# A change to a kernel

A Trainium2 kernel in raw Bass. Each change is traced through the code before it is run; then its result is given, and at the end why.

## The inputs

From the reference program:

~~~python
D_MODEL = 2048
BATCH = 1
SEQ = 256
DEPTH = 2
HEAD_DIM = 128
MIX_WIDTH = 2048
Q_BLOCK = 128
ROPE_THETA = 10000.0
EPS = 1e-6
MASKED = -1e30
FORCED = 1e9
NSA_HEADS = 8
NSA_KV_GROUPS = 2
NSA_CMP_LEN = 32
NSA_CMP_STRIDE = 16
NSA_CMP_HIDDEN = 256
NSA_SEL_LEN = 64
NSA_SEL_TOPN = 16
NSA_WINDOW = 512
DIFF_HEADS = 4
DIFF_QK_DIM = 64
DIFF_V_DIM = 128
DSA_HEADS = 12
DSA_KV_HEADS = 4
IDX_HEADS = 16
IDX_DIM = 64
DSA_TOPK_MAX = 256
MEM_HEADS = 4
MEM_LEN = 256
EVEN_SPLITS = (
    NSA_HEADS * HEAD_DIM,
    6 * NSA_KV_GROUPS * HEAD_DIM,
    NSA_HEADS * 3,
    NSA_HEADS * HEAD_DIM,
    DIFF_HEADS * 2 * DIFF_QK_DIM,
    DIFF_HEADS * 2 * DIFF_QK_DIM,
    DIFF_HEADS * DIFF_V_DIM,
    DIFF_HEADS * DIFF_V_DIM,
    MEM_HEADS * HEAD_DIM,
    MEM_HEADS * HEAD_DIM,
)
EVEN_IN = sum(EVEN_SPLITS)
ODD_IN = sum(ODD_SPLITS)
N_MIXERS = 2
N_ATTN_LAYERS = (DEPTH + N_MIXERS - 1) // N_MIXERS
N_RNN_LAYERS = DEPTH // N_MIXERS
GRID_W = 64
N_KV_HEADS = 4
CONV_W = 4
def setup_inputs(seed=0):
    out = dict(first_inputs(seed))
    for name, value in second_inputs(seed + 1).items():
        if name != "x":
            out[name + "_2"] = value
    return out
def setup_inputs(seed=0):
    import zlib
    import numpy as np
    out = dict(_drawn_inputs(seed))
    spreads = {}
    factors = {'mem_norm_gain': 8.0,
     'mem_qk_gain': 8.0,
     'nsa_qk_gain': 8.0,
     'diff_qk_gain': 4.472,
     'diff_lambda': 5.586,
     'diff_subln_gain': 4.977,
     'dsa_qk_gain': 8.0,
     'norm_mix_2': 3.554,
     'norm_ffn_2': 2.804,
     'attn_q_gain_2': 8.0,
     'attn_k_gain_2': 8.0,
     'rnn_b_a_2': 49.386,
     'rnn_b_i_2': 36.29,
     'rnn_conv_b_2': 3.407}
    for name, (base, spread) in spreads.items():
        noise = np.random.default_rng([zlib.crc32(name.encode()), seed]).standard_normal(out[name].shape)
        drawn = base * np.exp(spread * noise) if base else spread * noise
        out[name] = __import__('jax').numpy.asarray(drawn.astype(out[name].dtype))
    for name, factor in factors.items():
        out[name] = (out[name] * factor).astype(out[name].dtype)
    return out
~~~

## The kernel

This version passes the check below. Parts that the changes do not touch are left out, as marked.

~~~python
import math
from contextlib import ExitStack
import numpy as np
import concourse.bass as bass
import concourse.mybir as mybir
F32 = mybir.dt.float32
F32R = mybir.dt.float32r
BF16 = mybir.dt.bfloat16
ACT = mybir.ActivationFunctionType
ALU = mybir.AluOpType
AX = mybir.AxisListType.X
P = 128
T = 256
# ... lines 14 to 18 left out
DH = 128
NSA_H, NSA_G = 8, 2
NSA_R = NSA_H // NSA_G
DIFF_H, DIFF_D = 4, 64
# ... lines 23 to 26 left out
GQA_H, GQA_G = 16, 4
CMP_LEN, CMP_STRIDE, CMP_HID = 32, 16, 256
NCMP = (T - CMP_LEN) // CMP_STRIDE + 1
D_FF = 5632
FT = D_FF // P
CHUNK = 512
RAW = 4
# ... lines 34 to 38 left out
EVEN = dict(q=0, kc=1024, vc=1280, ks=1536, vs=1792, kw=2048, vw=2304, g=2560, z=2584,
            bq=3608, bk=4120, bv=4632, bz=5144, mq=5656, mz=6168)
# ... lines 41 to 54 left out
LAMBDA_INIT = 0.8 - 0.6 * math.exp(-0.3 * 0)
# ... lines 56 to 79 left out
    for half, tag in ((64, "128"), (32, "64")):
        put("cos" + tag, np.cos(angles(tok, half)))
        put("sin" + tag, np.sin(angles(tok, half)))
    last = np.zeros((64,), np.int64)
# ... lines 84 to 94 left out
class Signal:
    def __init__(self, ctx, nc, name, step=1):
        self.sem = ctx.enter_context(nc.semaphore(name))
        self.base = 0
        self.step = step
    def at(self, n):
        return (self.base + n) * self.step
    def advance(self, n):
        self.base += n
    def mark(self):
        return Mark(self.sem, self.base, self.step)
class Mark:
    def __init__(self, sem, base, step):
        self.sem, self.base, self.step = sem, base, step
    def at(self, n):
        return (self.base + n) * self.step
class Chain:
    def __init__(self, ctx, nc, name):
        self.sem = ctx.enter_context(nc.semaphore(name))
# ... lines 114 to 120 left out
def build(nc, i, out):
    ctx = ExitStack()
    with ctx:
# ... lines 124 to 128 left out
        def take(name, shape, dt=F32, offset=None):
# ... lines 130 to 157 left out
        e.CB, _ = take("causal_bf16", [P, P], BF16)
        e.IB, _ = take("ident_bf16", [P, P], BF16)
        e.NB, nb_off = take("topk_bias_bf16", [P, MT, T], BF16)
        e.LAM, _ = take("lambda", [P, 8])
# ... lines 162 to 184 left out
        e.turned = lambda q: e.PR[:, q % 2, (2048, 3608)[q // 2]:(2048, 3608)[q // 2] + 4 * T]
        e.PS = ctx.enter_context(nc.psum_tensor("psum", [P, 8, 512], F32))
# ... lines 187 to 198 left out
        e.s_hroot = Signal(ctx, nc, "s_hroot")
        e.s_hnorm = Signal(ctx, nc, "s_hnorm")
        e.s_roped = Signal(ctx, nc, "s_roped")
        e.s_turned = Signal(ctx, nc, "s_turned")
        e.s_quarterturned = Signal(ctx, nc, "s_quarterturned")
# ... lines 204 to 209 stand in the diff
        e.s_inverse = Signal(ctx, nc, "s_inverse")
        e.s_factor = Signal(ctx, nc, "s_factor")
        e.s_pturned = Signal(ctx, nc, "s_pturned")
        e.s_pcopied = Signal(ctx, nc, "s_pcopied")
        e.s_pv = Signal(ctx, nc, "s_pv")
# ... lines 215 to 226 left out
        e.s_first = Signal(ctx, nc, "s_first")
# ... lines 228 to 291 left out
        e.v_chain, e.a_chain, e.p_chain = (Chain(ctx, nc, f"s_{n}_chain") for n in ("vector", "scalar", "pool"))
# ... lines 293 to 297 left out
        flow.add(Gemm, evac="kv", prep=Summed(e, GC_MEM, [e.s_early] + [e.s_memt[b // 2] for b in range(1, 8)], STREAM), beside=Constants(e))
        even = Even(e)
        flow.add(Gemm, evac="proj", prep=Given(e, e.X[:], GC_NORM, e.s_x, [e.s_xt[b // 2] for b in range(8)], GIVEN_LEAD), post=even.heads, beside=even)
        flow.add(Gemm, evac="resid", prep=LateGated(e, even, [(EVEN["q"], EVEN["z"], 1024), (EVEN["bq"], EVEN["bz"], 512),
                                                              (EVEN["mq"], EVEN["mz"], 512)], MIXED_LEAD))
        odd = Odd(e)
        flow.add(Gemm, evac="proj", prep=Norm(e, e.X[:], GC_NORM + KT, lead=CHUNK_LEAD, quarters=(0, 1, 2)), post=odd.heads, beside=odd)
        flow.add(Gemm, evac="resid", prep=LateGated(e, odd, [(ODD["q"], ODD["z"], 1536), (ODD["mq"], ODD["mz"], 512)]))
        gqa = Gqa(e)
        flow.add(Gemm, evac="proj", prep=Norm(e, e.X[:], GC_MIX, lead=CHUNK_LEAD, quarters=(0, 1, 2)), post=gqa.heads, beside=gqa)
        proj = flow.stages[-1]
        flow.add(Gemm, evac="resid", prep=GqaTurn(e, gqa, proj), beside=GqaLate(gqa, proj.granules), order=LATE_QUARTER)
        flow.add(FfnUp, prep=Norm(e, e.X[:], GC_FFN, lead=CHUNK_LEAD, quarters=(0, 1, 2)))
        flow.add(FfnDown)
        rnn = Recurrent(e)
        flow.add(Gemm, evac="xy", prep=Norm(e, e.X[:], GC_MIX + KT, lead=HALF_LEAD), beside=rnn)
        flow.add(Gemm, evac="resid", prep=RnnTurn(e, rnn))
        flow.add(FfnUp, prep=Norm(e, e.X[:], GC_FFN + KT, lead=CHUNK_LEAD, quarters=(0, 1, 2)))
# ... lines 316 to 322 left out
        return dict(first=CHUNK, view=lambda c, q: v[:, q, :, bass.ds(c * CHUNK, CHUNK)])
    def chunked(w, chunks):
        v = w.rearrange("(q k p) n -> p q k n", p=P, k=4)
        return dict(first=chunks[0][1], chunks=chunks, view=lambda c, q: v[:, q, :, chunks[c][0]:chunks[c][0] + chunks[c][1]])
# ... lines 327 to 344 left out
def load(e, sp, g, dst, src, k=None):
    slot = k
# ... lines 347 to 349 left out
    sp.dma_start(dst, src).then_inc(e.s_load[slot].sem, 16)
# ... lines 351 to 357 left out
def arrived(e, eng, slot, rounds):
    eng.wait_ge(e.s_load[slot].sem, e.s_load[slot].at(rounds))
# ... lines 360 to 400 left out
class Stage:
# ... lines 402 to 413 left out
    def split_hi(self, act, j, slot, rounds, n=GRAN):
        e = self.e
        if not self.opening(j):
            act.wait_ge(self.load[slot].sem, self.load[slot].at(rounds))
        for b in range(2):
            if self.opening(j):
                self.prep.turn_hi(act, 0, (b,))
                if b == 0:
                    act.wait_ge(e.s_opening.sem, e.s_opening.at(1))
                    e.nc.scalar.activation(e.WH[0][:, 0:n // 4], e.RAW[0][:, 0:n // 4], ACT.Copy).then_inc(e.s_openhi.sem, 1)
                    act.wait_ge(e.s_opening_next.sem, e.s_opening_next.at(1))
                    e.nc.scalar.activation(e.WH[0][:, n // 4:n // 2], e.RAW[0][:, n // 4:n // 2], ACT.Copy).then_inc(self.hi.sem, 1)
# ... lines 426 to 430 left out
            e.nc.scalar.activation(e.WH[(2 * slot + b) % HL][:, 0:n // 2], e.RAW[slot][:, b * n // 2:(b + 1) * n // 2],
                                   ACT.Copy).then_inc(self.hi.sem, 1)
    def split_lo(self, dve, j, slot, n=GRAN, between=None):
# ... lines 434 to 458 left out
class Gemm(Stage):
    def __init__(self, e, prev, evac, prep=None, post=None, beside=None, order=()):
# ... lines 461 to 467 left out
        self.kind, self.post, self.last = evac, post, n - 1
# ... lines 469 to 474 left out
        self.evac = e.s_evac.mark()
# ... lines 476 to 483 left out
        at = 2 * ((self.first_bank + c) % 2)
# ... lines 485 to 489 left out
    def sync(self, sp):
        e = self.e
        for j, (c, q) in enumerate(self.order):
# ... lines 493 to 497 left out
            if self.opening(j):
                dst = e.RAW[0][:].rearrange("p (k n) -> p k n", n=w)
                for k, part in enumerate((e.s_opening, e.s_opening_next)):
                    sp.dma_start(dst[:, k:k + 1], self.view(c, q)[:, k:k + 1]).then_inc(part.sem, 16)
                self.prev.second(sp)
                sp.dma_start(dst[:, 2:4], self.view(c, q)[:, 2:4]).then_inc(e.s_load[0].sem, 16)
            elif not self.fetched(j):
                load(e, sp, self.g0 + j, e.RAW[j % 4][:, 0:4 * w].rearrange("p (k n) -> p k n", n=w), self.view(c, q), j % 4)
    def evacuate(self, eng, c):
# ... lines 507 to 509 left out
        if self.kind in ("proj", "xy", "kv"):
            if self.kind == "kv":
                dst = e.KV[:, c // 2][:, :, c % 2 * CHUNK:c % 2 * CHUNK + w]
            elif self.kind == "xy":
                dst = self.beside.tokens(c)
            else:
                dst = e.PR[:, :, x0:x0 + w]
# ... lines 517 to 584 left out
        for part in (self.prep, self.beside, self.post):
# ... lines 586 to 625 left out
class First(Stage):
# ... lines 627 to 631 left out
    def before_load(self, sp, j):
        e, i = self.e, self.e.i
        if j == 0:
            sp.dma_start(e.turned(0)[:, 0:2 * T], i["mem_turned"][:, 0:2 * T]).then_inc(e.s_early.sem, 16)
        if 0 < j < 4:
            sp.dma_start(e.turned(j), i["mem_turned"][:, 4 * j * T:4 * (j + 1) * T]).then_inc(e.s_memt[j].sem, 16)
        if j == 6:
            sp.dma_start(e.CT[:, P:CT_N], i["consts"][:, P:CT_N]).then_inc(e.s_const.sem, 16)
        if 8 <= j < 12:
# ... lines 641 to 645 left out
            sp.dma_start(e.turned(q), i["x_turned"][:, 4 * q * T:4 * (q + 1) * T]).then_inc(e.s_xt[q].sem, 16)
# ... lines 647 to 650 left out
    def second(self, sp):
        e = self.e
        sp.dma_start(e.turned(0)[:, 2 * T:4 * T], e.i["mem_turned"][:, 2 * T:4 * T]).then_inc(e.s_memt[0].sem, 16)
# ... lines 654 to 668 left out
class Constants:
# ... lines 670 to 685 left out
    def pool(self, pool):
# ... lines 687 to 691 left out
        for at, src in self.row_loads:
            pool.dma_start(e.G[:, at:at + src.shape[1]], src.to_broadcast([P, src.shape[1]])).then_inc(e.s_rows.sem, 16)
# ... lines 694 to 697 left out
    def scalar(self, act, s):
# ... lines 699 to 701 left out
        if s == self.LAMBDA:
            act.wait_ge(e.s_setup.sem, e.s_setup.at(1))
            nc.scalar.activation(e.LAM[:, 2:4], e.LAM[:, 0:2], ACT.Exp).then_inc(e.s_setup.sem, 1)
    def vector(self, dve, s):
        e, nc, ch = self.e, self.e.nc, self.e.v_chain
        if s == self.COPY:
# ... lines 708 to 711 left out
            ch(dve, nc.vector.tensor_copy(e.CB[:], e.CT[:, CT["causal"]:CT["causal"] + P]))
            ch(dve, nc.vector.tensor_copy(e.IB[:], e.CT[:, 0:P]))
            for at, n, f in ((GROW["mem"], DH, DH ** -0.5), (GROW["mem"] + 2 * DH, DH, DH ** -0.5),
                             (GROW["nsa"], DH, DH ** -0.5), (GROW["diff"], DIFF_D, DIFF_D ** -0.5),
                             (GROW["dsa"], DH, DH ** -0.5), (GROW["aq"], DH, DH ** -0.5),
                             (GROW["subln"], DH, 1.0 - LAMBDA_INIT)):
                ch(dve, nc.vector.tensor_scalar(e.G[:, at:at + n], e.G[:, at:at + n], float(f), None, ALU.mult))
            lam = e.G[:, GROW["lam"]:GROW["lam"] + 256].rearrange("p (a b d) -> p a b d", a=2, b=2)
            ch(dve, nc.vector.tensor_tensor(e.STAT[:, 0:128].rearrange("p (a d) -> p a d", a=2), lam[:, :, 0, :], lam[:, :, 1, :], ALU.mult))
            nc.vector.tensor_reduce(e.LAM[:, 0:2], e.STAT[:, 0:128].rearrange("p (a d) -> p a d", a=2), AX, ALU.add).then_inc(e.s_setup.sem, 1)
# ... lines 722 to 729 stand in the diff
        self.out, self.evac = e.s_out.mark(), prev.evac
        e.s_out.advance(4)
    def sync(self, sp):
        e = self.e
        dst = e.out[0].rearrange("(m p) d -> p m d", p=P)
        for part, (m, lo, hi) in enumerate(((slice(0, MT), 0, 2), (slice(0, 1), 2, 4), (slice(1, 2), 2, 3), (slice(1, 2), 3, 4))):
            cols = slice(lo * CHUNK, hi * CHUNK)
            sp.wait_ge(self.evac.sem, self.evac.at(part + 1))
            sp.dma_start(dst[:, m, cols], e.X[:, m, cols]).then_inc(self.out.sem, 16)
# ... lines 739 to 747 left out
        self.banks, self.mid_tensor, self.before = banks, mid_tensor, before
# ... lines 749 to 758 left out
class Turn:
# ... lines 760 to 763 left out
        self.turned, self.ahi, self.alo = e.s_turned.mark(), e.s_ahi.mark(), e.s_alo.mark()
# ... lines 765 to 770 left out
    def turn(self, pe, q):
        e = self.e
        for k in range(4 * q, 4 * q + 4):
            self.ready(pe, k)
            b = k // 2
            before = [x for x in range(b) if self.banks[x] == self.banks[b]]
            if k % 2 == 0 and before and before[-1] // 2 not in self.quarters:
                pe.wait_ge(self.alo.sem, self.alo.at(before[-1] + 1))
# ... lines 779 to 781 left out
            if k % 2:
                last.then_inc(self.turned.sem, 1)
# ... lines 784 to 790 left out
        if self.lead is not None and q in self.lead.mid_tensor:
            self.turn(pe, self.lead.mid_tensor[q])
    def after_tensor(self, pe, q):
        if self.lead is not None and q in self.lead.late_tensor:
# ... lines 795 to 802 left out
        if self.lead is not None and q in self.lead.late_halves:
# ... lines 804 to 811 left out
        if self.lead is not None and q in self.lead.late_halves:
# ... lines 813 to 827 left out
    def source(self, eng, b):
        eng.wait_ge(self.turned.sem, self.turned.at(b + 1 - 2 * len(self.quarters)))
# ... lines 830 to 859 left out
class Norm(Turn):
# ... lines 861 to 868 left out
    def source(self, eng, b):
        q = b // 2
        if q in self.quarters:
            eng.wait_ge(self.qturned.sem, self.qturned.at(self.quarters.index(q) + 1))
# ... lines 873 to 877 left out
    def blocks(self, dve, j):
        e = self.e
        for q, first, count in self.quarters and BLOCK_SLOTS[self.slots].get(j, ()):
            if first == 0:
                dve.wait_ge(*self.final[q])
            for n in range(first, first + count):
                rows, cols = divmod(n, 4)
                src = self.src[32 * rows:32 * rows + 32, :, q * CHUNK:(q + 1) * CHUNK].rearrange("p m (k x c) -> p m k x c", k=4, x=4)[:, :, :, cols, :]
                dst = e.XB[32 * cols:32 * cols + 32, 4 * q:4 * q + 4, :].rearrange("p k (m x t) -> p m k x t", m=MT, x=4)[:, :, :, rows, :]
# ... lines 887 to 909 left out
    def after_lo(self, dve, q):
        super().after_lo(dve, q)
        e = self.e
        if q == 3:
# ... lines 914 to 916 left out
            e.nc.vector.reciprocal(e.RS[:], self.rt).then_inc(self.scaled.sem, 1)
# ... lines 918 to 933 left out
class Summed(Given):
# ... lines 935 to 956 left out
    def sum_lo(self, dve, j):
# ... lines 958 to 962 left out
        if j == self.MEAN:
# ... lines 964 to 966 left out
            e.nc.vector.reciprocal(e.RS[:], self.rt).then_inc(self.scaled.sem, 1)
# ... lines 968 to 978 left out
        tiles = [val + t * P for val, gate, w in parts for t in range(w // P)]
# ... lines 980 to 984 left out
        self.evac, self.chunks = prev.evac, prev.chunks
# ... lines 986 to 998 left out
def heads(view, at, n, w=DH):
    return view[:, :, at:at + n * w].rearrange("p m (h d) -> p m h d", h=n)
class Heads:
# ... lines 1002 to 1004 left out
        self.evac, self.square, self.hsquare, self.hmean, self.hroot, self.hnorm = (
            s.mark() for s in (e.s_evac, e.s_square, e.s_hsquare, e.s_hmean, e.s_hroot, e.s_hnorm))
        self.chunks = [[] for _ in chunks]
        of = lambda x: [c for c, (x0, w) in enumerate(chunks) if x0 <= x < x0 + w][0]
        for col, count, w, gain, rot in groups:
# ... lines 1010 to 1038 left out
        out, at = [], c0
# ... lines 1040 to 1053 left out
        at = 64 + (job["index"] % 5 * 3 + kind) * 16
        return self.e.STAT[:, at:at + n]
    def scalar(self, act, c, q):
        e = self.e
        jobs = self.of(c)
        if q == 1 and jobs:
            act.wait_ge(self.evac.sem, self.evac.at(c + 1))
            if jobs[0]["index"]:
                act.wait_ge(self.hmean.sem, self.hmean.at(jobs[0]["index"]))
# ... lines 1063 to 1068 left out
        if q == 2:
            for job in jobs:
                act.wait_ge(self.hmean.sem, self.hmean.at(job["index"] + 1))
                e.nc.scalar.activation(self.stat(job, 1), self.stat(job, 0), ACT.Sqrt).then_inc(self.hroot.sem, 1)
    def vector(self, dve, c, q):
        e = self.e
        ch = e.v_chain
        for job in self.of(c):
            h, w = job["v"].shape[2:]
            if q == 1:
                dve.wait_ge(self.hsquare.sem, self.hsquare.at(job["index"] + 1))
# ... lines 1080 to 1082 left out
            if q == 2:
                dve.wait_ge(self.hroot.sem, self.hroot.at(job["index"] + 1))
# ... lines 1085 to 1094 left out
    def pool(self, pool):
        e = self.e
        ch = e.p_chain
        mult = lambda out, a, b: e.nc.gpsimd.tensor_tensor(out, a, b, ALU.mult)
        for n, job in enumerate(self.jobs):
# ... lines 1100 to 1105 left out
            else:
                pool.wait_ge(self.hnorm.sem, self.hnorm.at(job["index"] + 1))
# ... lines 1108 to 1124 left out
            elif job["rot"] is not None:
                if job["gain"] is not None:
                    ch(pool, last)
                cos, sin, pairs = job["rot"]
                half = w // (2 * pairs)
# ... lines 1130 to 1171 left out
def tab(e, name, pairs, a, half, h):
    t = e.CT[:, CT[name]:CT[name] + MT * pairs * half].rearrange("p (m a d) -> p m a d", m=MT, a=pairs)[:, :, a, :]
    return t.unsqueeze(2).to_broadcast([P, MT, h, half])
class Pairs:
    TURN, VALUES, STATS = 1, 2, 304
    def __init__(self, e, turns, pairs, E, PT):
        self.e, self.turns, self.pairs, self.E, self.PT = e, turns, pairs, E, PT
        self.at = {p["slot"]: n for n, p in enumerate(pairs)}
        self.order = sorted(turns)
        self.hturned, self.hcopied, self.score, self.negmax, self.exp, self.clamped, self.inverse, self.factor, self.pturned, self.pcopied, \
# ... lines 1182 to 1192 stand in the diff
    def final(self, slot):
        return self.stored.sem, self.stored.at(1 + max(n for s, n in self.at.items() if s <= slot))
    def turned(self, x):
        k = max(k for k, s in enumerate(self.order) if x in self.turns[s]["cols"])
        return self.hcopied.sem, self.hcopied.at(k + 1)
# ... lines 1198 to 1203 stand in the diff
        return self.e.PS[:, 5, :].rearrange("p (i k) -> p i k", i=2)[:, :, 0:self.pairs[n]["keys"]]
    def O(self, n):
        return self.e.PS[:, 6, 0:T].rearrange("p (i d) -> p i d", i=2)
# ... lines 1207 to 1217 stand in the diff
    def sync(self, sp, s):
        pass
    def pool(self, pool):
        pass
    def tensor(self, pe, s):
        e, nc = self.e, self.e.nc
        if s in self.turns:
            t, k = self.turns[s], self.order.index(s)
# ... lines 1226 to 1233 left out
            last.then_inc(self.hturned.sem, 1)
        if s in self.at:
            n = self.at[s]
            p = self.pairs[n]
            for ready in p["scores"]:
# ... lines 1239 to 1246 stand in the diff
            last.then_inc(self.score.sem, 1)
        if self.VALUES and s - self.VALUES in self.at:
            n = self.at[s - self.VALUES]
            p = self.pairs[n]
            pe.wait_ge(self.pcopied.sem, self.pcopied.at(n + 1))
            if n:
# ... lines 1253 to 1259 stand in the diff
            last.then_inc(self.pv.sem, 1)
        if s - self.TURN in self.at:
            n = self.at[s - self.TURN]
# ... lines 1263 to 1269 stand in the diff
            last.then_inc(self.pturned.sem, 1)
    def scalar(self, act, s):
        e, nc = self.e, self.e.nc
        if s - 2 in self.at:
            n = self.at[s - 2]
            act.wait_ge(self.negmax.sem, self.negmax.at(n + 1))
            if n:
                act.wait_ge(self.pturned.sem, self.pturned.at(n))
            for i in range(2):
                nc.scalar.activation(self.E[:, i, 0:self.pairs[n]["keys"]], self.S(n)[:, i, :], ACT.Exp, bias=self.col(0, n)[:, i:i + 1],
                                     accum_out=self.col(1, n)[:, i:i + 1]).then_inc(self.exp.sem, 1)
        if s - 2 - self.TURN in self.at:
            n = self.at[s - 2 - self.TURN]
            act.wait_ge(self.pturned.sem, self.pturned.at(n + 1))
            self.copy(act, n)
        if s - 2 in self.turns:
            t, k = self.turns[s - 2], self.order.index(s - 2)
# ... lines 1287 to 1290 left out
    def between(self, dve, s):
        nc = self.e.nc
        if s - 2 in self.at:
            n = self.at[s - 2]
            if self.VALUES and n >= 4:
                dve.wait_ge(self.stored.sem, self.stored.at(n - 3))
            self.maxima(dve, n)
        if self.VALUES and s - 2 - self.VALUES in self.at:
            n = self.at[s - 2 - self.VALUES]
            p = self.pairs[n]
            dve.wait_ge(self.pv.sem, self.pv.at(n + 1))
            if n in self.factors:
                dve.wait_ge(self.factor.sem, self.factor.at(self.factors.index(n) + 1))
                r = self.col(4, n)
# ... lines 1305 to 1314 stand in the diff
                ins = nc.vector.scalar_tensor_tensor(p["dst"], self.O(n)[:, 1, :], r[:, 1:2], p["dst"], ALU.mult, ALU.add)
            else:
                ins = nc.vector.tensor_tensor(p["dst"], self.O(n), r.unsqueeze(2).to_broadcast([P, 2, DH]), ALU.mult)
# ... lines 1318 to 1332 stand in the diff
    QUADS, GROUPS = 4, CMP_LEN // 4
    FOLD, SECOND = (14, 22), (15, 23)
    STATS_AT = 368
    def __init__(self, e):
        c, pr, kv = EVEN, e.PR, e.KV[:, 0]
        self.e, self.heads = e, even_heads(e)
        evac = e.s_evac.mark()
        self.evac = evac
        head = lambda x, m: pr[:, m, x:x + DH]
        keys = lambda view, x: view[:, :, x:x + DH]
        turn = lambda view, x, ready, cols=None: dict(view=view[:, :, x:x + 2 * P], heads=2, ready=ready, cols=range(x, x + 2 * P) if cols is None else cols)
        ready = self.heads.final
        self.raw, self.blocks, self.prepared, self.group, self.parts, self.fold, self.hidden, self.second, self.ksquare, self.kmean, \
# ... lines 1346 to 1351 left out
        turns = {8: turn(kv, 0, [ready(None)], ()), 9: turn(kv, 256, [ready(None)], (None,)),
                 12: turn(pr, 0, [ready(0)]), 13: turn(pr, 256, [ready(0)]), 16: turn(pr, 512, [ready(512)]), 17: turn(pr, 768, [ready(512)]),
                 20: turn(pr, c["ks"], [ready(c["ks"])]), 23: turn(pr, c["kw"], [ready(c["kw"])]),
                 32: turn(pr, c["bq"], [ready(c["bq"])]), 33: turn(pr, c["bq"] + 256, [ready(c["bq"])]),
                 36: turn(pr, c["bk"], [ready(c["bk"])]), 37: turn(pr, c["bk"] + 256, [ready(c["bk"])]),
                 44: turn(pr, c["mq"], [ready(c["mq"]), (self.added.sem, self.added.at(2))]), 45: turn(pr, c["mq"] + 256, [ready(c["mq"])])}
        self.order, self.turns, self.hcopied = sorted(turns), turns, e.s_hcopied.mark()
        pairs = []
        for h in range(NSA_H):
            g = h // NSA_R * DH
            for m in range(MT):
                pairs.append(dict(slot=self.ATTEND + 2 * h + m, keys=(m + 1) * P, q=[head(h * DH, m)] * 2,
                                  k=[keys(pr, c[x] + g)[:, 0:m + 1, :] for x in ("ks", "kw")], v=[keys(pr, c[x] + g) for x in ("vs", "vw")],
# ... lines 1365 to 1380 stand in the diff
                              mask=None, scores=[self.turned(x), self.turned(None)], values=[], dst=keys(pr, x), sum=None, factor=None))
        buffers = pr[:, :, c["kc"]:c["kc"] + 512].rearrange("p j (i k) -> p j i k", i=2)
        super().__init__(e, turns, pairs, buffers[:, 0], buffers[:, 1])
        late = EVEN_CHUNKS[10][0]
        self.weights = [pr[:, :, x:x + 512] for x in (c["bz"], c["mz"], c["mq"], late + 312)]
        self.BLOCKS = pr[:, :, c["bq"]:c["bq"] + 1024].rearrange("p j (l x) -> p j l x", l=CMP_LEN)
        self.PARTS = pr[:, 0, c["bv"]:c["bv"] + 512].rearrange("p (j n) -> p j n", j=2)
        self.HIDT = pr[:, 1, c["bv"]:c["bv"] + 256].rearrange("p (j i g c) -> p j i g c", j=2, i=2, g=NSA_G)
        self.KC, self.SQ = (pr[0:64, 1, c["bv"] + x:c["bv"] + x + DH] for x in (256, 384))
# ... lines 1390 to 1410 left out
        two = s - self.COMPRESS - 4
# ... lines 1412 to 1419 left out
    def tensor(self, pe, s):
# ... lines 1421 to 1431 left out
        two = s - self.COMPRESS
# ... lines 1433 to 1448 left out
        if s in self.SECOND:
# ... lines 1450 to 1454 left out
            last.then_inc(self.second.sem, 1)
# ... lines 1456 to 1458 left out
        if s == self.CHOSEN:
            pe.wait_ge(self.compressed.sem, self.compressed.at(1))
            pe.wait_ge(*self.turned(768))
# ... lines 1462 to 1468 left out
        if s == self.PROBS:
            pe.wait_ge(self.cprob.sem, self.cprob.at(1))
            pe.wait_ge(*self.turned(EVEN["kw"]))
# ... lines 1472 to 1475 left out
        if s in self.ADDED:
# ... lines 1477 to 1479 left out
            if k >= 2:
                pe.wait_ge(*self.turned(EVEN["mq"] + 256))
# ... lines 1482 to 1489 left out
    def scalar(self, act, s):
# ... lines 1491 to 1494 left out
        if s - 1 in self.FOLD:
            j = self.FOLD.index(s - 1)
            act.wait_ge(self.group.sem, self.group.at((j + 1) * self.GROUPS))
            nc.scalar.activation(self.PARTS[:, j, :], e.PS[:, 6 - j, 0:CMP_HID], ACT.Copy).then_inc(self.parts.sem, 1)
# ... lines 1499 to 1504 left out
        if s == self.SECOND[0] + 2:
            act.wait_ge(self.second.sem, self.second.at(1))
# ... lines 1507 to 1514 left out
        if s == self.PROBS + 2:
            act.wait_ge(self.cturned.sem, self.cturned.at(1))
            for m in range(MT):
                nc.scalar.activation(self.ECT(m), e.PS[0:64, 6 + m, :], ACT.Copy).then_inc(self.ccopied.sem, 1)
        n = MT * DIFF_H
        if s == self.SUBLAYER:
            act.wait_ge(*super().final(self.DIFF + 7))
# ... lines 1522 to 1527 left out
        at = self.STATS_AT + (2 * k + m) * 8
        return self.e.STAT[:, at:at + 8]
    def vector(self, dve, s):
# ... lines 1531 to 1572 left out
        if s == self.SECOND[1] + 2:
            dve.wait_ge(self.second.sem, self.second.at(2))
            nc.vector.tensor_copy(e.VC[:], e.PS[0:64, 4, 128:128 + DH]).then_inc(self.compressed.sem, 1)
        shape = [P, NSA_R, NSA_G, NCMP]
# ... lines 1577 to 1622 left out
class Odd(Pairs):
    UNITS = {9: (0, 3), 10: (1, 3), 12: (0, 0), 13: (1, 0), 17: (0, 1), 18: (1, 1), 19: (0, 2), 20: (1, 2)}
    TWICE, SELECT, ATTEND, MEMORY = 9, 23, 31, 43
    def __init__(self, e):
        c, pr, kv = ODD, e.PR, e.KV[:, 1]
        self.e, self.heads = e, odd_heads(e)
        evac = e.s_evac.mark()
        head = lambda x, m: pr[:, m, x:x + DH]
        keys = lambda view, x: view[:, :, x:x + DH]
# ... lines 1632 to 1634 left out
        self.copied, self.index, self.relu, self.accumulated, self.biased = (
            s.mark() for s in (e.s_twice, e.s_index, e.s_relu, e.s_accumulated, e.s_biased))
# ... lines 1637 to 1646 left out
        values = [(evac.sem, evac.at(8))]
        pairs = []
        for h in range(0, DSA_H, 2):
            for m in range(MT):
                n = (m + 1) * P
                pairs.append(dict(slot=self.ATTEND + h + m, keys=n, q=[head(x * DH, m) for x in (h, h + 1)],
                                  k=[keys(pr, c["k"] + x // 3 * DH)[:, 0:m + 1, :] for x in (h, h + 1)],
                                  v=[keys(pr, c["v"] + x // 3 * DH) for x in (h, h + 1)], mask=(e.NB[:, m, 0:n], 0),
                                  scores=[self.turned(h * DH), self.turned(c["k"] + (h + 1) // 3 * DH), (self.biased.sem, self.biased.at(1))], values=values,
                                  dst=pr[:, m, h * DH:(h + 2) * DH].rearrange("p (i d) -> p i d", i=2), sum=None, factor=None))
        for h in range(MEM_H):
            x = c["mq"] + h * DH
            pairs.append(dict(slot=self.MEMORY + h, keys=T, q=[head(x, m) for m in range(MT)], k=[keys(kv, h * DH)] * 2, v=[keys(kv, 512 + h * DH)] * 2,
                              mask=None, scores=[self.turned(x), self.turned(None)], values=[], dst=keys(pr, x), sum=None, factor=None))
# ... lines 1661 to 1667 left out
        self.evac = evac
# ... lines 1669 to 1677 left out
    def tensor(self, pe, s):
        e, nc = self.e, self.e.nc
        super().tensor(pe, s)
        if s in self.UNITS:
# ... lines 1682 to 1684 left out
            pe.wait_ge(*self.turned(iq))
            pe.wait_ge(*self.turned(ik))
            if u:
                pe.wait_ge(self.relu.sem, self.relu.at(u))
            for a in range(2):
                for b in range(2):
                    rows = slice(64 * b, 64 * b + 64)
# ... lines 1692 to 1742 left out
        both = lambda step: ch(dve, [step(m) for m in range(MT)][-1])
# ... lines 1744 to 1755 left out
class Gqa(Pairs):
    SCORES, TURN, VALUES = 12, 1, None
    LATE = {26: 12, 27: 13, 28: 14, 29: 15}
    HALVES = {29: 6, 31: 7}
    def __init__(self, e):
        pr = e.PR
        self.e, self.heads = e, gqa_heads(e)
        k0, v0 = GQA_H * DH, (GQA_H + GQA_G) * DH
# ... lines 1764 to 1770 left out
        keys = lambda x: pr[:, :, x:x + DH]
        pairs = []
        for h in range(GQA_H):
            k = k0 + h // (GQA_H // GQA_G) * DH
            pairs.append(dict(slot=self.SCORES + h, keys=T, q=[pr[:, m, h * DH:(h + 1) * DH] for m in range(MT)], k=[keys(k)] * 2, mask=None,
                              scores=[self.turned(h * DH), self.turned(k0), self.turned(k0 + 256)], sum=None, factor=None))
# ... lines 1777 to 1779 left out
        self.evac, self.normed, self.tables = e.s_evac.mark(), e.s_normed.mark(), e.s_tables.mark()
# ... lines 1781 to 1787 left out
        at = kt * T + i * P
# ... lines 1789 to 1795 left out
    def values(self, pe, h, bank):
# ... lines 1797 to 1821 left out
class GqaTurn(Turn):
# ... lines 1823 to 1838 left out
    def half(self, pe, h):
# ... lines 1840 to 1844 left out
        last = self.gqa.values(pe, h, self.banks[b])
# ... lines 1846 to 1896 left out
class FfnUp(Stage):
# ... lines 1898 to 1920 left out
    def scalar(self, act):
        e = self.e
        def body(f):
            first = isinstance(f, int)
# ... lines 1925 to 1953 left out
    def turn(self, dve, f, first, count):
# ... lines 1955 to 1957 left out
        for n in range(first, first + count):
            rows, cols = divmod(n, 4)
            src = e.HID[32 * rows:32 * rows + 32, :, :].rearrange("p m (k x c) -> p m k x c", k=4, x=4)[:, :, :, cols, :]
            dst = e.HT[32 * cols:32 * cols + 32, 4 * f:4 * f + 4, :].rearrange("p k (m x t) -> p m k x t", m=MT, x=4)[:, :, :, rows, :]
# ... lines 1962 to 1968 left out
    def vector(self, dve):
        for f in range(self.n):
            for g in range(8):
                slot = 2 * (g - 2)
# ... lines 1973 to 1984 left out
    def tensor(self, pe):
        e, prep = self.e, self.prep
        def products(f, part):
            first = isinstance(f, int) and f == 0
# ... lines 1989 to 2014 left out
class FfnDown(Stage):
# ... lines 2016 to 2019 left out
        self.evac = e.s_evac.mark()
        self.part = e.s_part.mark()
# ... lines 2022 to 2029 left out
        at = KT - 4 if isinstance(j, int) and j == self.n - 1 else 0
# ... lines 2031 to 2109 left out
    def products(self, kk, h, m, hh, hl, q, s, at, first=False, final=False, part=None):
# ... lines 2111 to 2119 left out
    def tensor(self, pe):
        up = self.prev
        final = self.n - 1
        def body(j):
            hh, hl = self.tiles(j)
            for q in range(4):
                first = isinstance(j, int) and j == 0 and q == 0
# ... lines 2127 to 2144 left out
        at = lambda h, k: (2 * (2 + h) + k) % HL
# ... lines 2146 to 2161 left out
class Recurrent:
# ... lines 2163 to 2267 left out
    def vector(self, dve, s):
# ... lines 2269 to 2276 left out
        if k is not None:
            for b in range(2):
                n = 2 * k + b
                dve.wait_ge(self.centre.sem, self.centre.at(n + 1))
                for tap, shift in ((0, 2), (1, 1), (3, -1)):
                    for j in range(2):
                        at = 2 * n + j
                        dst = e.XC[:, at, max(shift, 0):T + min(shift, 0)]
# ... lines 2285 to 2348 left out
        self.evac = prev.evac
# ... lines 2350 to 2416 left out
COLUMNS = ["norm_gain", "mem_norm_gain", "norm_mix_2", "norm_ffn_2", "rnn_conv_w_2", "rnn_conv_b_2", "rnn_b_a_2", "rnn_b_i_2",
           "rnn_lambda_2", "nsa_cmp_pos"]
def columns(inputs):
    rows = [np.asarray(inputs[name]).reshape(-1, P) for name in COLUMNS] + [np.ones((1, P), np.float32)]
    return np.ascontiguousarray(np.concatenate(rows).T)
def turned(a):
    return np.ascontiguousarray(np.asarray(a)[0].reshape(T, KT, P).transpose(2, 1, 0).reshape(P, KT * T))
# ... lines 2424 to 2437 left out
~~~

## The check

Each version is built for the chip and then run in the instruction-level simulator with its race detector on. The run must end, and the outputs must be finite and agree with the reference within bounds. A version can fail by a data race, a semaphore race, a deadlock, NaN or inf, wrong values, a read of memory that it has not written, or a refusal by the build. The simulator fills memory that was never written with NaN and refuses most reads of bytes that still belong to an earlier tile.

## Change 1, to the kernel above

~~~diff
--- before.py
+++ after.py
@@ -204,6 +204,7 @@
         e.s_ahi = Signal(ctx, nc, "s_ahi")
         e.s_alo = Signal(ctx, nc, "s_alo")
         e.s_score = Signal(ctx, nc, "s_score")
+        e.s_mixed = Signal(ctx, nc, "s_mixed")
         e.s_negmax = Signal(ctx, nc, "s_negmax")
         e.s_exp = Signal(ctx, nc, "s_exp")
         e.s_clamped = Signal(ctx, nc, "s_clamped")
@@ -722,8 +723,8 @@
         if s == self.LAMBDA:
             dve.wait_ge(e.s_setup.sem, e.s_setup.at(2))
             ch(dve, nc.vector.tensor_tensor(e.LAM[:, 4:5], e.LAM[:, 3:4], e.LAM[:, 2:3], ALU.subtract))
-            for i in (6, 7):
-                nc.vector.tensor_scalar(e.LAM[:, i:i + 1], e.LAM[:, 4:5], -LAMBDA_INIT, None, ALU.add)
+            nc.vector.memset(e.LAM[:, 6:7], 1.0)
+            nc.vector.tensor_scalar(e.LAM[:, 7:8], e.LAM[:, 4:5], -LAMBDA_INIT, None, ALU.add)
 class Store(Stage):
     def __init__(self, e, prev):
         super().__init__(e, prev, 0)
@@ -1182,11 +1183,12 @@
             self.pv, self.first, self.stored = (s.mark() for s in (e.s_hturned, e.s_hcopied, e.s_score, e.s_negmax, e.s_exp, e.s_clamped, e.s_inverse,
                                                                    e.s_factor, e.s_pturned, e.s_pcopied, e.s_pv, e.s_first, e.s_stored))
         self.factors = [n for n, p in enumerate(pairs) if p["factor"] is not None]
+        self.blends, self.mixed = [n for n, p in enumerate(pairs) if p["sum"] == "mixed"], e.s_mixed.mark()
         self.sums = [n for n, p in enumerate(pairs) if p["sum"] == "pair"]
     def end(self):
         e, n = self.e, len(self.pairs)
         for s, k in ((e.s_hturned, len(self.turns)), (e.s_hcopied, len(self.turns)), (e.s_exp, 2 * n), (e.s_factor, len(self.factors)),
-                     (e.s_first, len(self.sums))):
+                     (e.s_first, len(self.sums)), (e.s_mixed, len(self.blends))):
             s.advance(k)
         for s in (e.s_score, e.s_negmax, e.s_clamped, e.s_inverse, e.s_pturned, e.s_pcopied, e.s_pv, e.s_stored):
             s.advance(n)
@@ -1198,6 +1200,8 @@
     def col(self, kind, n):
         at = self.STATS + (n % 4 * 5 + kind) * 2
         return self.e.STAT[:, at:at + 2]
+    def sides(self, n):
+        return 1 if n in self.blends else 2
     def S(self, n):
         return self.e.PS[:, 4, :].rearrange("p (i k) -> p i k", i=2)[:, :, 0:self.pairs[n]["keys"]]
     def TP(self, n):
@@ -1207,11 +1211,14 @@
     def flipped(self, n, i, kt):
         return self.TP(n)[:, i, kt * P:(kt + 1) * P]
     def ready(self, n):
+        if n in self.blends:
+            return self.mixed.sem, self.mixed.at(self.blends.index(n) + 1)
         return self.exp.sem, self.exp.at(2 * n + 2)
     def copy(self, act, n):
         if n:
             act.wait_ge(self.pv.sem, self.pv.at(n))
-        self.e.nc.scalar.activation(self.PT[:, :, 0:self.pairs[n]["keys"]], self.TP(n), ACT.Copy).then_inc(self.pcopied.sem, 1)
+        i = slice(0, self.sides(n))
+        self.e.nc.scalar.activation(self.PT[:, i, 0:self.pairs[n]["keys"]], self.TP(n)[:, i], ACT.Copy).then_inc(self.pcopied.sem, 1)
     def maxima(self, dve, n):
         dve.wait_ge(self.score.sem, self.score.at(n + 1))
         self.e.nc.vector.tensor_reduce(self.col(0, n), self.S(n), AX, ALU.max, negate=True).then_inc(self.negmax.sem, 1)
@@ -1239,8 +1246,12 @@
                 pe.wait_ge(*ready)
             if n:
                 pe.wait_ge(self.exp.sem, self.exp.at(2 * n))
+            if n in self.blends:
+                for i in range(2):
+                    nc.tensor.matmul(self.S(n)[:, i, :].rearrange("p (m k) -> p m k", k=P), p["q"][i], p["k"][i], start=True, stop=True)
             for i in range(2):
-                last = nc.tensor.matmul(self.S(n)[:, i, :].rearrange("p (m k) -> p m k", k=P), p["q"][i], p["k"][i], start=True, stop=True)
+                if n not in self.blends:
+                    last = nc.tensor.matmul(self.S(n)[:, i, :].rearrange("p (m k) -> p m k", k=P), p["q"][i], p["k"][i], start=True, stop=True)
                 if p["mask"] is not None:
                     bias, k0 = p["mask"]
                     last = nc.tensor.matmul(self.S(n)[:, i, k0:k0 + bias.shape[-1]], e.IB[:], bias, start=False, stop=True, skip_group_check=True)
@@ -1253,7 +1264,7 @@
                 pe.wait_ge(self.stored.sem, self.stored.at(n))
             for ready in p["values"]:
                 pe.wait_ge(*ready)
-            for i in range(2):
+            for i in range(self.sides(n)):
                 for kt in range(p["keys"] // P):
                     last = nc.tensor.matmul(self.O(n)[:, i, :], self.PT[:, i, kt * P:(kt + 1) * P], p["v"][i][:, kt, :], start=(kt == 0),
                                             stop=(kt == p["keys"] // P - 1))
@@ -1263,7 +1274,7 @@
             pe.wait_ge(*self.ready(n))
             if n:
                 pe.wait_ge(self.pcopied.sem, self.pcopied.at(n))
-            for i in range(2):
+            for i in range(self.sides(n)):
                 for kt in range(self.pairs[n]["keys"] // P):
                     at = slice(kt * P, (kt + 1) * P)
                     last = nc.tensor.transpose(self.flipped(n, i, kt), self.E[:, i, at], e.CT[:, 0:P])
@@ -1305,10 +1316,8 @@
             else:
                 dve.wait_ge(self.inverse.sem, self.inverse.at(n + 1))
                 r = self.col(3, n)
-            if p["sum"] == "before":
-                dve.wait_ge(self.stored.sem, self.stored.at(n))
-                for i in range(2):
-                    ins = nc.vector.scalar_tensor_tensor(p["dst"][:, i, :], self.O(n)[:, i, :], r[:, i:i + 1], p["dst"][:, i, :], ALU.mult, ALU.add)
+            if p["sum"] == "mixed":
+                ins = nc.vector.tensor_copy(p["dst"], self.O(n)[:, 0, :])
             elif p["sum"] == "pair":
                 nc.vector.tensor_scalar(p["dst"], self.O(n)[:, 0, :], r[:, 0:1], None, ALU.mult).then_inc(self.first.sem, 1)
                 dve.wait_ge(self.first.sem, self.first.at(self.sums.index(n) + 1))
@@ -1318,15 +1327,24 @@
             ins.then_inc(self.stored.sem, 1)
     def vector(self, dve, s):
         e, nc = self.e, self.e.nc
-        if s - 2 - self.TURN in self.at:
-            n = self.at[s - 2 - self.TURN]
-            dve.wait_ge(self.exp.sem, self.exp.at(2 * n + 2))
-            nc.vector.tensor_scalar(self.col(2, n), self.col(1, n), 1e-30, None, ALU.max).then_inc(self.clamped.sem, 1)
-            dve.wait_ge(self.clamped.sem, self.clamped.at(n + 1))
-            nc.vector.reciprocal(self.col(3, n), self.col(2, n)).then_inc(self.inverse.sem, 1)
-            if n in self.factors:
-                dve.wait_ge(self.inverse.sem, self.inverse.at(n + 1))
-                nc.vector.tensor_tensor(self.col(4, n), self.col(3, n), self.pairs[n]["factor"], ALU.mult).then_inc(self.factor.sem, 1)
+        if s - 2 - self.TURN in self.at and self.at[s - 2 - self.TURN] not in self.blends:
+            self.sums_inverted(dve, self.at[s - 2 - self.TURN])
+        if s - 2 in self.at and self.at[s - 2] in self.blends:
+            n = self.at[s - 2]
+            self.sums_inverted(dve, n)
+            dve.wait_ge(self.factor.sem, self.factor.at(self.factors.index(n) + 1))
+            first, second = (self.E[:, i, 0:self.pairs[n]["keys"]] for i in range(2))
+            e.v_chain(dve, nc.vector.tensor_scalar(first, first, self.col(4, n)[:, 0:1], None, ALU.mult))
+            nc.vector.scalar_tensor_tensor(first, second, self.col(4, n)[:, 1:2], first, ALU.mult, ALU.add).then_inc(self.mixed.sem, 1)
+    def sums_inverted(self, dve, n):
+        nc = self.e.nc
+        dve.wait_ge(self.exp.sem, self.exp.at(2 * n + 2))
+        nc.vector.tensor_scalar(self.col(2, n), self.col(1, n), 1e-30, None, ALU.max).then_inc(self.clamped.sem, 1)
+        dve.wait_ge(self.clamped.sem, self.clamped.at(n + 1))
+        nc.vector.reciprocal(self.col(3, n), self.col(2, n)).then_inc(self.inverse.sem, 1)
+        if n in self.factors:
+            dve.wait_ge(self.inverse.sem, self.inverse.at(n + 1))
+            nc.vector.tensor_tensor(self.col(4, n), self.col(3, n), self.pairs[n]["factor"], ALU.mult).then_inc(self.factor.sem, 1)
 class Even(Pairs):
     COMPRESS, CHOSEN, PROBS, ATTEND, DIFF, MEMORY, SUBLAYER = 6, 18, 25, 24, 40, 48, 52
     ADDED = {42: (0, 0), 43: (1, 0), 46: (0, 1), 47: (1, 1)}
@@ -1365,16 +1383,14 @@
                                   mask=(e.CB[:], m * P), scores=[self.turned(h * DH), self.turned(c["kw"]), (self.compressed.sem, self.compressed.at(2))],
                                   values=[(evac.sem, evac.at(6)), (self.ccopied.sem, self.ccopied.at(2))], dst=head(h * DH, m), sum="pair",
                                   factor=pr[:, m, c["g"] + 3 * h + 1:c["g"] + 3 * h + 3]))
-        for h in range(0, DIFF_H, 2):
-            q, k, v = ([c[x] + (h + i) * DH for i in range(2)] for x in ("bq", "bk", "bv"))
+        halves = [slice(part * DIFF_D, (part + 1) * DIFF_D) for part in range(2)]
+        for h in range(DIFF_H):
+            q, k, v = (c[x] + h * DH for x in ("bq", "bk", "bv"))
             for m in range(MT):
-                for part in range(2):
-                    rows = slice(part * DIFF_D, (part + 1) * DIFF_D)
-                    pairs.append(dict(slot=self.DIFF + 2 * h + 2 * m + part, keys=(m + 1) * P, q=[pr[rows, m, x:x + DH] for x in q],
-                                      k=[pr[rows, 0:m + 1, x:x + DH] for x in k], v=[keys(pr, x) for x in v], mask=(e.CB[:], m * P),
-                                      scores=[self.turned(q[0]), self.turned(k[0])], values=[(evac.sem, evac.at(9))],
-                                      dst=pr[:, m, q[0]:q[0] + 2 * DH].rearrange("p (i d) -> p i d", i=2), sum="before" if part else None,
-                                      factor=e.LAM[:, 6:8] if part else None))
+                pairs.append(dict(slot=self.DIFF + 2 * h + m, keys=(m + 1) * P, q=[pr[rows, m, q:q + DH] for rows in halves],
+                                  k=[pr[rows, 0:m + 1, k:k + DH] for rows in halves], v=[keys(pr, v)], mask=(e.CB[:], m * P),
+                                  scores=[self.turned(q), self.turned(k)], values=[(evac.sem, evac.at(9))],
+                                  dst=pr[:, m, q:q + DH], sum="mixed", factor=e.LAM[:, 6:8]))
         for h in range(MEM_H):
             x = c["mq"] + h * DH
             pairs.append(dict(slot=self.MEMORY + h, keys=T, q=[head(x, m) for m in range(MT)], k=[keys(kv, h * DH)] * 2, v=[keys(kv, 512 + h * DH)] * 2,
~~~

### Trace

1. Hunks in order.
   - a) New semaphore `s_mixed`.
   - b) `Constants.vector`: LAM column 6 becomes 1.0 by memset; column 7 keeps `-LAMBDA_INIT` added to LAM column 4.
   - c) `Pairs.__init__`/`end`: the list `blends`, the mark `mixed`, and its advance.
   - d) `sides(n)`: 1 for a blend, else 2.
   - e) `ready` and `copy`: a blend's transpose waits on `mixed`; the copy covers one side of PT and TP (bank 5).
   - f) Scores: for blends both matmuls into bank 4 come first, then the two mask matmuls.
   - g) Values matmuls (bank 6) and transposes (bank 5) loop over `sides`.
   - h) Store: "before" is replaced by "mixed", a copy of O side 0.
   - i) `vector`: `sums_inverted` is split out; blends run it at slot+2 and mix E in place.
   - j) `Even`: DIFF pairs become one head with two 64-row halves, at slots 40 to 47.

2. Hunk b. Does column 6 have its writer before the factor multiply? The memset writes LAM[:, 6:7] and the next line LAM[:, 7:8]; both are VectorE instructions on disjoint columns. The reader is `self.pairs[n]["factor"]` in `sums_inverted`, also VectorE, whose previous instruction waits `self.inverse`. Neither writer increments a semaphore, so order against that reader rests on later VectorE instructions. The many waits before slot 42 separate them in the program. The wait on `self.inverse`, raised by a VectorE instruction issued after both writers, covers them. Arithmetic: side 0 is scaled by 1/sum0, side 1 by (LAM column 4 minus LAMBDA_INIT)/sum1, which agrees with the removed part-1 factor.

3. Hunk j counts. The old loop had h=0,2, m=0,1, part=0,1: 8 pairs at 40+2h+2m+part, that is 40 to 47. The new one has h=0..3, m=0,1 at 40+2h+m: again 40 to 47, 8 pairs. All other counts by n keep their totals; `factors` grows from 16+4 to 16+8, and `s_factor` advances by `len(self.factors)`. `s_mixed` advances by 8, equal to the 8 increments. `super().final(self.DIFF + 7)` still names slot 47. `turned(q)` for q = bq, bq+128, bq+256, bq+384 falls in turns 32 and 33, each covering 256 columns, so every head has a wait.

4. Hunk j, destinations. `dst=pr[:, m, q:q + DH]` overwrites the turned queries of token tile m, head h. The only scores reading that block belong to the same pair, and the store follows pv, which follows mixed, exp and score. Keys lie at bk and values at bv. This closes by `dve.wait_ge(self.pv.sem, self.pv.at(n + 1))`.

5. Hunk i, orders of the shared counts. At s=42 the first `if` handles slot 39 and the second slot 40, so `clamped`, `inverse` and `factor` rise in pair order. At s=49 slot 47 was mixed; slot 48 is inverted at s=51. No overtaking occurs. Could VectorE wait for an exp whose negmax it has not yet issued? `maxima` for slot p is issued in `between(p+2)`, and the blend waits exp in `vector(p+2)`. If the caller runs `between` first this is satisfiable; the caller is left out, so this stays unproved.

6. Hunk i, E buffer. `first` is written by a chained multiply, then by the scalar_tensor_tensor that increments `mixed`. The chain call stands between the two, needed because the Trainium skill warns that VectorE's DRAIN does not make a read-after-write safe. PE transposes after `mixed.at(k+1)`; the next exp into E waits `pturned.at(n)`, which comes after that. Side 1 is read only by the mixing instruction, whose `mixed` precedes that `pturned`. E is safe from overwriting.

7. Hunks d, e, g, h shapes. `TP(n)[:, 0:1]` is [P, 1, keys], as is PT's slice. `p["v"]` has one entry and only i=0 is indexed. O side 0 is [P, 128], as is `dst`. Each loop still leaves a `last`: keys are 128 or 256, hence one or two tiles. Nothing reads side 1 of PT or O for a blend.

8. Hunk f, run by hand for slot 41 (h=0, m=1, keys=256). `S(n)` is bank 4: side 0 has fp32 columns 0 to 255, side 1 columns 256 to 511. The blend loop issues matmul A, q rows 0 to 63, columns 0 to 255, `start=True`; then matmul B, q rows 64 to 127, columns 256 to 511, `start=True`. The second loop then issues mask matmul 0, `start=False`, columns 128 to 255; and mask matmul 1, columns 384 to 511.

   Do A's written bits survive B? The Trainium skill's PSUM page says a first_mm matmul clears the bits of the whole 2 KiB bank on every quadrant that it writes, leaving the data. B writes all 128 query rows, so all four quadrants are cleared. A's data remain in columns 0 to 255 but their bits are clear; only columns 256 to 511 are then set.

   Mask 0 has `start=False`, so on columns 128 to 255 it finds clear bits and overwrites. The scores of side 0's diagonal block are replaced by `e.IB` times the bias: 0 where allowed, a huge negative number where masked. Mask 1 finds B's bits set and adds, as intended.

   The same at slot 40 (m=0, keys=128): A covers columns 0 to 127, B 256 to 383, mask 0 rewrites all of 0 to 127. Side 0 loses every score. Slot 47 (h=3, m=1) behaves as slot 41.

   The old order was A, mask 0, B, mask 1: mask 0 ran while A's bits were set, and B's clear touched only finished sums. `skip_group_check=True` on the masks indicates that a group check is skipped there.

9. Consequence. For tokens 0 to 127 the first softmax of every diff head becomes uniform over the causal prefix. For tokens 128 to 255 the diagonal half has scores 0 beside real scores for keys 0 to 127. The maximum, exp and sum stay finite, so no NaN follows from this. The `diff_qk_gain` factor of 4.472 makes the true scores far from flat, so the mixed output differs widely.

10. Hunk f, a second question: may A and B run together? They use rows 0 to 63 and 64 to 127, hence different row tiles, into one bank. The Trainium skill says different row tiles may not access one bank at the same time and that software must synchronise them. Nothing separates A and B, where formerly `pe.wait_ge(self.exp.sem, self.exp.at(2 * n))` stood between score matmuls of different row halves. On silicon this is a possible collision. It depends on timing, and whether a check tracking a single engine's queue reports it is not settled by the code.

11. Weighing. The cleared bits are certain on every schedule: all eight DIFF pairs take their first side from an overwritten mask block. The row-tile conflict in bank 4 is possible and would count as a data race. The unseen VectorE caller order is a smaller risk. The forecast is a run that ends with finite but wrong values.

Verdict before the run: it gives wrong values (chance of passing: 4 in 100).

### Result

The version failed with a data race.

~~~text
PsumBankConflict: PSUM bank conflict (core 0): PE WRITE(psum) and the earlier PE WRITE(psum) both use PSUM bank 4, partitions 0-31, and nothing orders them: the earlier instruction is PE instruction #1690 and engine PE is only synchronized with PE instructions through #1665. PSUM collision: two Tensor Engine matmuls from different row tiles (stationary operands at SBUF partitions 0 and 64, tiling mode 64x128) write the same PSUM bank quadrant (partitions 0-127 and 0-127) without ordering. The PE array runs different row tiles of one tiling mode concurrently; on trn2 this is NRT error 1004 (PSUM_COLLISION) at 4 or more fp32 columns per matmul and silently wrong sums at 1-2 columns.
Prior Instruction I-11161 :  PE Matmult wait:S[s_exp]>=32 out=[dt.float32@psum_set+2048:[[4096, 128], [1, 128]]] in=[dt.float32@proj_64_set+4120:[[13360, 64], [1, 128]], dt.float32@proj_64_set+3608:[[13360, 64], [1, 128]]] start_tensor_calc=True stop_tensor_calc=True tile_size=(64, 128) tile_position=(0, 0) 
Current Instruction I-11162 :  PE Matmult out=[dt.float32@psum_set+2304:[[4096, 128], [1, 128]]] in=[dt.float32@proj_64_set+859160:[[13360, 64], [1, 128]], dt.float32@proj_64_set+858648:[[13360, 64], [1, 128]]] start_tensor_calc=True stop_tensor_calc=True tile_size=(64, 128) tile_position=(64, 0) 
~~~

## Trying a fix

Steps 10 and 8 found the two halves. I-11161 (rows 0, S[s_exp]>=32, so n=16, slot 40) and I-11162 (rows 64) are matmuls A and B, PE synchronized only through #1665. A repair can order A before B and finish mask 0 before B clears bank 4.

~~~diff
--- before.py
+++ after.py
@@ -206,4 +206,5 @@
         e.s_score = Signal(ctx, nc, "s_score")
         e.s_mixed = Signal(ctx, nc, "s_mixed")
+        e.s_halfscore = Signal(ctx, nc, "s_halfscore")
         e.s_negmax = Signal(ctx, nc, "s_negmax")
         e.s_exp = Signal(ctx, nc, "s_exp")
@@ -1185,9 +1186,10 @@
         self.factors = [n for n, p in enumerate(pairs) if p["factor"] is not None]
         self.blends, self.mixed = [n for n, p in enumerate(pairs) if p["sum"] == "mixed"], e.s_mixed.mark()
+        self.halfscore = e.s_halfscore.mark()
         self.sums = [n for n, p in enumerate(pairs) if p["sum"] == "pair"]
     def end(self):
         e, n = self.e, len(self.pairs)
         for s, k in ((e.s_hturned, len(self.turns)), (e.s_hcopied, len(self.turns)), (e.s_exp, 2 * n), (e.s_factor, len(self.factors)),
-                     (e.s_first, len(self.sums)), (e.s_mixed, len(self.blends))):
+                     (e.s_first, len(self.sums)), (e.s_mixed, len(self.blends)), (e.s_halfscore, len(self.blends))):
             s.advance(k)
         for s in (e.s_score, e.s_negmax, e.s_clamped, e.s_inverse, e.s_pturned, e.s_pcopied, e.s_pv, e.s_stored):
@@ -1247,13 +1249,12 @@
             if n:
                 pe.wait_ge(self.exp.sem, self.exp.at(2 * n))
-            if n in self.blends:
-                for i in range(2):
-                    nc.tensor.matmul(self.S(n)[:, i, :].rearrange("p (m k) -> p m k", k=P), p["q"][i], p["k"][i], start=True, stop=True)
             for i in range(2):
-                if n not in self.blends:
-                    last = nc.tensor.matmul(self.S(n)[:, i, :].rearrange("p (m k) -> p m k", k=P), p["q"][i], p["k"][i], start=True, stop=True)
+                last = nc.tensor.matmul(self.S(n)[:, i, :].rearrange("p (m k) -> p m k", k=P), p["q"][i], p["k"][i], start=True, stop=True)
                 if p["mask"] is not None:
                     bias, k0 = p["mask"]
                     last = nc.tensor.matmul(self.S(n)[:, i, k0:k0 + bias.shape[-1]], e.IB[:], bias, start=False, stop=True, skip_group_check=True)
+                if i == 0 and n in self.blends:
+                    last.then_inc(self.halfscore.sem, 1)
+                    pe.wait_ge(self.halfscore.sem, self.halfscore.at(self.blends.index(n) + 1))
             last.then_inc(self.score.sem, 1)
         if self.VALUES and s - self.VALUES in self.at:
~~~

Each blend now issues A, mask 0, a completion wait, B, mask 1. The wait separates the row tiles, and mask 0 adds while A's bits are set. The new semaphore receives eight increments, matched by its advance. The next pair already waits for both exps. Remaining risks are one more semaphore and a deadlock hidden so far, if VectorE's unseen caller runs `vector` before `between`; both seem smaller than the case for passing. Chance of passing: 85 in 100.

The patched version passed the check.

The run confirms that A, mask 0, a completion wait, B and mask 1 pass; the patched version was not run on a chip. It cures the fault: the wait orders the row tiles, and mask 0 adds before B clears the bits. Neither half of the repair was run alone. It gives up the change's matmuls-first order and any overlap of A with B. The deadlock that the forecast left open did not occur.

## Why change 1 failed

The rule is on the Trainium skill's PSUM page: different row tiles must not access one bank at the same time, and software must synchronise them. Before the change both sides of a DIFF pair used the same `rows`. The other half was a later pair, behind `pe.wait_ge(self.exp.sem, self.exp.at(2 * n))`.

A chip would be harmed: the page gives error 1004 at 4 or more fp32 columns per matmul, and these write 128.

The trace in hindsight. Step 10 found the fault, but step 11 ranked it as merely "possible", below the overwritten mask block. Step 10 made the collision depend on timing and left open whether a check would report it. A detector of unordered accesses needs only that no wait or explicit drain orders this pair of row tiles, and the printed loop shows neither between them. B is issued before either mask matmul, so the conflict is met before any wrong score exists.

Step 8's second fault follows from the PSUM page, but its effect on the outputs was not run. The patched version does not have it, because it issues each mask directly after its own matmul.

When a change brings together matmuls of different row tiles of one tiling mode, that is, with operands that start in different row groups of the array, check whether they write the same PSUM bank and quadrant, and look for a completion wait or an explicit drain between them, since queue order does not suffice across row tiles of one tiling mode.
